# A change to a kernel

A Trainium2 kernel in raw Bass. Each change is traced through the code before it is run; then its result is given, and at the end why.

## The inputs

From the reference program:

~~~python
D_MODEL = 2048
BATCH = 1
SEQ = 256
DEPTH = 1
HEAD_DIM = 128
D_MIX = D_MODEL
POOL_WIDTH = D_MIX // 4
N_POOL_GROUPS = 4
POOL_GROUP_DIM = POOL_WIDTH // N_POOL_GROUPS
POOL_WINDOWS = (2, 4, 8, 16)
ATTN_WIDTH = D_MIX // 2
N_ATTN_HEADS = ATTN_WIDTH // HEAD_DIM
LRU_WIDTH = D_MIX - POOL_WIDTH - ATTN_WIDTH
N_LRU_BLOCKS = 4
LRU_BLOCK_DIM = LRU_WIDTH // N_LRU_BLOCKS
LRU_CONV_WIDTH = 4
LRU_C = 8.0
D_FF = ((8 * D_MODEL // 3 + 255) // 256) * 256
FFN_CONV_WIDTH = 3
Q_BLOCK = 128
N_IN = POOL_WIDTH + 3 * ATTN_WIDTH + N_ATTN_HEADS + 2 * LRU_WIDTH
EPS = 1e-6
DEPTH_2 = 2
CHUNK = 64
N_MEM = 256
N_BRANCH = 4
BRANCH_WIDTH = D_MODEL // 4
N_HEADS = BRANCH_WIDTH // HEAD_DIM
IDX_HEADS = 8
IDX_DIM = 64
TOPK_MAX = 256
ROPE_BASE = 10000.0
W = BRANCH_WIDTH
SPLIT_SIZES = (W, W, W, W, IDX_HEADS * IDX_DIM, IDX_DIM, IDX_HEADS,
               W, W, W, W,
               W, W, W, W,
               W, W,
               N_BRANCH * D_MODEL)
def setup_inputs(seed=0):
    out = dict(first_inputs(seed))
    for name, value in second_inputs(seed + 1).items():
        if name != "x":
            out[name + "_2"] = value
    return out
def setup_inputs(seed=0):
    import zlib
    import numpy as np
    out = dict(_drawn_inputs(seed))
    spreads = {}
    factors = {'lru_conv_b': 4.928,
     'lru_ba': 23.192,
     'lru_bi': 8.0,
     'ffn_conv_b': 7.256,
     'qk_norm_g_2': 8.0,
     'ret_norm_g_2': 5.935,
     'hgrn_norm_g_2': 5.833}
    for name, (base, spread) in spreads.items():
        noise = np.random.default_rng([zlib.crc32(name.encode()), seed]).standard_normal(out[name].shape)
        drawn = base * np.exp(spread * noise) if base else spread * noise
        out[name] = jnp.asarray(drawn.astype(out[name].dtype))
    for name, factor in factors.items():
        out[name] = (out[name] * factor).astype(out[name].dtype)
    return out
~~~

## The kernel

This version passes the check below. Parts that the changes do not touch are left out, as marked.

~~~python
import itertools
from contextlib import ExitStack
import numpy as np
import concourse.bass as bass
from concourse import mybir
F32 = mybir.dt.float32
F32R = mybir.dt.float32r
ALU = mybir.AluOpType
ACT = mybir.ActivationFunctionType
AX = mybir.AxisListType
P = 128
S = 256
TB = S // P
D = 2048
KD = D // P
# ... lines 16 to 19 left out
RING = 4
# ... lines 21 to 25 left out
PARTS = 2
AH = D // PARTS
ADA_RING = 5
ADA_SLOTS = (14, 15, 16, 17, 18, 4, 5, 6, 7)
LAYERS = 2
# ... lines 31 to 49 left out
BEFORE = [max((v for v in range(u) if BANK[FRONT[v]] == BANK[FRONT[u]]), default=None) for u in range(len(FRONT))]
# ... lines 51 to 61 left out
BLOCKS = [q * KD + 2 * s + c for s in range(GT) for q in (1, 0) for c in range(2)]
# ... lines 63 to 66 left out
M_GATE2 = len(BLOCKS)
BLOCKS += [5 * KD + k for k in range(KD)]
CHUNKS = [(n, h) for n in range(len(BLOCKS)) for h in range(PARTS)]
EARLY = PARTS * M_GATE1
ADA_PLACE = [i % len(ADA_SLOTS) if i < EARLY else (i - EARLY) % ADA_RING for i in range(len(CHUNKS))]
# ... lines 72 to 83 left out
def layer_uses():
# ... lines 85 to 91 left out
    for kind, branch, n, tiles in order:
# ... lines 93 to 96 left out
        uses.append(Use(kind, branch, n, at, tiles, acts, dves))
        at += tiles
    assert at == LTILES
# ... lines 100 to 124 left out
NCON = _at
# ... lines 126 to 131 left out
class Steps:
# ... lines 133 to 139 left out
    def enter(self, index, per):
        self.outer.append((self.base, self.count))
        self.base = self.base + self.count + index * per
        self.count = 0
    def leave(self, trips, per):
        assert self.count == per, (self.count, per)
        base, count = self.outer.pop()
        self.base, self.count = base, count + trips * per
def build(nc, t):
    with ExitStack() as ctx:
# ... lines 150 to 165 left out
        con = sb("con_sb", [P, NCON])
# ... lines 167 to 173 left out
        def view(kb, *dims):
            n = int(np.prod(dims))
            assert int(kb * 256) + n <= 19456
# ... lines 177 to 188 left out
        def flat(v):
            names = "abcd"[:len(v.shape) - 1]
            return v.rearrange(f"p {' '.join(names)} -> p ({' '.join(names)})")
# ... lines 192 to 195 left out
        def C(name):
            return con[:, CON[name][0]:CON[name][1]]
# ... lines 198 to 224 left out
        mem_f = view(0, KD, S)
# ... lines 226 to 230 left out
        c_rows = slot(12, PARTS, AH)
# ... lines 232 to 245 left out
        mem_f1 = slot(4, KD, S)
# ... lines 247 to 249 left out
        con1 = con[:, 2 * P:2 * P + NCON1]
# ... lines 251 to 266 left out
        u_tok = view(28, TB, NW)
        g_cv = view(32, 4, S)
        a_f = view(36, 4, S)
        aT_hi = view_r(40, 4, S)
        aT_lo = view_r(44, 4, S)
        aT2_hi = view_r(48, 4, S)
        aT2_lo = view_r(52, 4, S)
        junk = view(36, TB, D)
        U = view(0, 5, TB, NW)
        QK2 = view(20, 2, NH, S)
        PT2 = view(20, NH, TB, S)
        qiT = view(20, 4, S)
        kiT = view(24, S)
        score = view(28, TB, S)
        ki2 = view(30, TB, P)
        small_u = view(31, TB, SMALL)
        br_f = view(32, 4, S)
        m_tmp = view(32, TB, NW)
        rel = view(36, IDX_HEADS, TB, S)
        sg = view(36, NB, TB, NW)
        merged = view(52, TB, D)
        yT_hi = view_r(68, 4, S)
        yT_lo = view_r(72, 4, S)
        mT_hi = view_r(0, KD, S)
        mT_lo = view_r(16, KD, S)
        rows_b = view(28, 2, TB, NW)
        rope_t = view(16, TB, NW)
        PT_b = view(28, NH, TB, S)
        T = [view(0, NH, S), view(16, NH, S), view(20, NH, S), view(24, NH, S)]
        spans = (view(10, NH * S // 4), view(8, NH * S // 2))
        A_c = view(28, NH, TB, S)
        sq_c = view(0, NH * S)
        PT_m = view(24, NH, TB, S)
        def sections_as_scores(kb):
            return view(kb, NH, TB, S)
        vec_in, con_in, late_in, cons1_in, x_in, mem1_in, band_in, fw_in, lw_in = map(
            sem, ("vec_in", "con_in", "late_in", "cons1_in", "x_in", "mem1_in", "band_in", "fw_in", "lw_in"))
        mem_in = [sem(f"mem_in{i}") for i in range(4)]
        ada_in = [sem(f"ada_in{i}") for i in range(len(ADA_SLOTS))]
        ffn_ada_in = [sem(f"ffn_ada_in{i}") for i in range(ADA_RING)]
        raw_in = [sem(f"raw_in{i}") for i in range(RING)]
        out_stored = sem("out_stored")
        hi_done, lo_done, tile_used = map(sem, ("hi_done", "lo_done", "tile_used"))
        evac_act, evac_dve = map(sem, ("evac_act", "evac_dve"))
        dve_step, act_step = map(sem, ("dve_step", "act_step"))
        section = sem("section")
        waited = sem("waited")
        c_in, c_ready, ada_used, bc_ready, mod_taken, mod2_ready = map(
            sem, ("c_in", "c_ready", "ada_used", "bc_ready", "mod_taken", "mod2_ready"))
        hT_hi_done, hm_ready, xr_ready = map(sem, ("hT_hi_done", "hm_ready", "xr_ready"))
        ssq_done, var_done, std_done = map(sem, ("ssq_done", "var_done", "std_done"))
        rows_ready, rowsT_ps, hf_done, hT_ready = map(sem, ("rows_ready", "rowsT_ps", "hf_done", "hT_ready"))
        hss_done, hstd_done, hn_ready = map(sem, ("hss_done", "hstd_done", "hn_ready"))
        T_ps, T_sb = map(sem, ("T_ps", "T_sb"))
        logit_ps, max_done, exp_done, P_T_ps, P_T_sb, o_ps = map(
            sem, ("logit_ps", "max_done", "exp_done", "P_T_ps", "P_T_sb", "o_ps"))
        silu_done, y_ready, y_T_ps, y_T_sb, y_split = map(
            sem, ("silu_done", "y_ready", "y_T_ps", "y_T_sb", "y_split"))
        bc_done = sem("bc_done")
        lam_in, lam_out = map(sem, ("lam_in", "lam_out"))
        zf_ps, zf_in, zf_out, F_ready, F_ps, F_sb, wf_hi_done, wf_ready = map(
            sem, ("zf_ps", "zf_in", "zf_out", "F_ready", "F_ps", "F_sb", "wf_hi_done", "wf_ready"))
        pool_ps, pool_sb = map(sem, ("pool_ps", "pool_sb"))
        lru_ps, lru_act, lru_dve = map(sem, ("lru_ps", "lru_act", "lru_dve"))
        ff_ps, ff_tap, ff_conv, ff_silu, aT_ready = map(
            sem, ("ff_ps", "ff_tap", "ff_conv", "ff_silu", "aT_ready"))
        small_ps, small_sb, idx_ps, idx_sb, rel_ps, rel_sb, rel_used = map(
            sem, ("small_ps", "small_sb", "idx_ps", "idx_sb", "rel_ps", "rel_sb", "rel_used"))
        rope_done, ret_ps, ret_sb = map(sem, ("rope_done", "ret_ps", "ret_sb"))
        K_ready, A_ps, A_sb = map(sem, ("K_ready", "A_ps", "A_sb"))
        merged_ready, mT_ps, mT_hi_done, mT_ready = map(
            sem, ("merged_ready", "mT_ps", "mT_hi_done", "mT_ready"))
        xb_ready, xT_ps, xT_hi_done, hk_ready, rs_ready, fg_in, x_normed = map(
            sem, ("xb_ready", "xT_ps", "xT_hi_done", "hk_ready", "rs_ready", "fg_in", "x_normed"))
        sw_hi_done, sw_ready, smallT_sb = map(sem, ("sw_hi_done", "sw_ready", "smallT_sb"))
        block = ctx.enter_context(nc.Block())
        END_A, END_B, END_C, END_M = range(1, 5)
        PER_END = 4
        A_FF, A_L, A_PER = 13, 13 + 2 * NFF, IN2 + 16
        V_OUT, V_FF, V_L, V_PER = 2, 2 + NB, 2 + NB + NB * NFF, 16 + NB
# ... lines 347 to 360 stand in the diff
            b = BANK[FRONT[u]]
            return pm_all[:, 2:4, :][:, tb, :] if b == 2 else pg[b][:, tb, :]
        AT0, AT = 2, 2
        @block.sync
# ... lines 365 to 396 stand in the diff
                    sp.dma_start(raw[:, g % RING, :],
                                 t["w"][bass.ds(group * GT + g, 1), :, :].rearrange("o p n -> (o p) n")
                                 ).then_inc(raw_in[g % RING], 16)
            with sp.Fori(G_FF, GROUPS) as group:
                tiles(group)
            tiles(GROUPS, count=RING)
            for n in range(NB):
                sp.wait_ge(xb_ready, LAYERS * NB + n + 1)
                sp.dma_start(t["out"][:, :, n * NW:(n + 1) * NW], x[:, :, n * NW:(n + 1) * NW]
                             ).then_inc(out_stored, 16)
            sp.wait_ge(out_stored, 16 * NB)
        @block.gpsimd
        def _(pool):
            pool.wait_ge(zf_ps, 1)
            pool.dma_start(band, t["band"]).then_inc(band_in, 16)
# ... lines 412 to 417 stand in the diff
                    pool.wait_ge(section, END_M)
                pool.dma_start(small_w[:, :], t["small_w"][l]).then_inc(lw_in, 16)
                pool.dma_start(lvec[:, :], t["lvec"][l]).then_inc(lw_in, 16)
                if l == 0:
                    pool.wait_ge(ff_ps, NFF * 4)
                    pool.dma_start(fg_rows, t["final_g"].partition_broadcast(P)).then_inc(fg_in, 16)
        @block.scalar
        def _(act):
            def split(group, tiles, first=False):
                for g in tiles:
                    act.wait_ge(raw_in[g % RING], 16 * (group * (GT // RING) + g // RING + 1))
                    if not first:
                        act.wait_ge(tile_used, group * GT + g - RING + 1)
                    act.activation(w_hi[:, g % RING, :, :].rearrange("p c n -> p (c n)"), raw[:, g % RING, :],
                                   ACT.Copy).then_inc(hi_done, 1)
            def take(group, b, dest, func=ACT.Copy):
                act.wait_ge(tile_used, (group + 1) * GT)
                act.activation(dest, flat(pg[b][:, :, :]), func).then_inc(evac_act, 1)
            def advance(group):
                split(group, range(4, GT))
                split(group + 1, range(4))
            def squares(occ, out):
                for tb in range(TB):
                    act.activation(out[:, tb, :], x[:, tb, :], ACT.Square,
                                   accum_out=ssq[:, tb:tb + 1]).then_inc(ssq_done, 1)
                act.wait_ge(var_done, occ + 1)
                act.activation(rstd, ssq, ACT.Sqrt).then_inc(std_done, 1)
            def head_std(occ, n):
                act.wait_ge(hss_done, occ + 1)
                act.activation(hrs[:, 0:n], hss[:, 0:n], ACT.Sqrt).then_inc(hstd_done, 1)
            def y_transposed(occ, dest, gain=None):
                for q in range(2):
                    act.wait_ge(y_T_ps, occ * 2 + q + 1)
                    for c in range(2):
                        k = 2 * q + c
                        i = act.activation(dest[:, k, :], pm[2 + q][:, c * S:(c + 1) * S], ACT.Copy,
                                           scale=1.0 if gain is None else gain[:, k:k + 1])
                    i.then_inc(y_T_sb, 1)
            def heads_T(value, banks, dest, scale=1.0):
                for i, b in enumerate(banks):
                    act.wait_ge(T_ps, value + i + 1)
                    act.activation(flat(dest[:, 2 * i:2 * i + 2, :]), pm[b][:, :], ACT.Copy,
                                   scale=scale).then_inc(T_sb, 1)
            fed = 0
            front_dest = {"mk0": mk_tok[0], "mv0": mv[:, 0, :, :], "x": Zx, "y": Zy, "p": Zp, "q0": Zq[0], "k0": Zk[0],
                          "v0": Zv[0], "q1": Zq[1], "k1": Zk[1], "v1": Zv[1], "mk1": mk_tok[1], "mv1": mv[:, 1, :, :]}
            front_takes = {F_END[u] - 1 + RING: u for u, name in enumerate(FRONT) if name in front_dest}
            def refill(p, src):
                act.activation(flat(hT_hi[:, 2 * p:2 * p + 2, :]), flat(src), ACT.Copy).then_inc(hT_hi_done, 1)
            def refill_at(g):
                p = g - RING - 88
                if p in (0, 1):
                    act.wait_ge(pool_sb, 4)
                    refill(p, y_pool[:, 2 * p:2 * p + 2, :])
                if p in (2, 3):
                    act.wait_ge(y_T_sb, 2)
                    refill(p, y_b0[:, 2 * p - 4:2 * p - 2, :])
                if p in (4, 5):
                    act.wait_ge(lru_dve, 5)
# ... lines 477 to 483 stand in the diff
                        act.wait_ge(hf_done, GT + p + 1)
                        refill(p, hf_2[:, 2 * p:2 * p + 2, :])
            def upto(t):
                nonlocal fed
                while fed < t:
                    g = fed
                    act.wait_ge(raw_in[g % RING], 16 * (g // RING + 1))
                    if g >= RING:
                        act.wait_ge(tile_used, g - RING + 1)
                    act.activation(w_hi[:, g % RING, :, :].rearrange("p c n -> p (c n)"), raw[:, g % RING, :],
                                   ACT.Copy).then_inc(hi_done, 1)
                    u = front_takes.get(g)
                    if u is not None:
                        act.wait_ge(tile_used, F_END[u])
                        act.activation(flat(front_dest[FRONT[u]]), flat(front_bank(u)), ACT.Copy
                                       ).then_inc(evac_act, 1)
                    refill_at(g)
                    fed += 1
            def rows_T(occ, q, dest, scaled):
                act.wait_ge(rowsT_ps, occ * GT + q + 1)
                for c in range(KC):
                    k = q * KC + c
                    src = pm[q % (4 if scaled else 3)][:, c * S:(c + 1) * S]
                    n = M_FF + 4 * q + c
                    if scaled:
                        i = act.activation(dest[:, k, :], src, ACT.Identity, bias=mod[:, n + 2:n + 3],
                                           scale=mod[:, n:n + 1])
                    else:
                        i = act.activation(dest[:, k, :], src, ACT.Copy)
                i.then_inc(hf_done, 1)
            def attn_at(t, occ, S_, PT):
                def exp(h):
                    act.wait_ge(max_done, occ * NH + h + 1)
                    for tb in range(TB):
                        i = act.activation(S_[:, h, tb, :], S_[:, h, tb, :], ACT.Exp,
                                           bias=nmax[:, 2 * h + tb:2 * h + tb + 1],
                                           accum_out=psum_of[:, 2 * h + tb:2 * h + tb + 1])
                    i.then_inc(exp_done, 1)
                def probs(h):
                    act.wait_ge(P_T_ps, occ * NH + h + 1)
                    act.activation(flat(PT[:, h, :, :]), pm[h][:, :], ACT.Copy).then_inc(P_T_sb, 1)
                upto(t)
                exp(0)
                upto(t + 1)
                exp(1)
                upto(t + 2)
                exp(2)
                probs(0)
                upto(t + 3)
                exp(3)
                probs(1)
                upto(t + 4)
                probs(2)
                upto(t + 5)
                probs(3)
            def broadcast(h, dest, bank):
                act.wait_ge(bc_ready, h + 1)
                at = (h % 2) * AH
                for n in range(2):
                    act.activation(dest[:, at + n * NW:at + (n + 1) * NW],
                                   pm[bank + n][:, :], ACT.Copy).then_inc(bc_done, 1)
            for p in range(4):
# ... lines 546 to 553 stand in the diff
            act.activation(t8[:, 4:12], t8[:, 4:12], ACT.Exp).then_inc(lam_out, 1)
            act.activation(spl[:, 0:4], spl[:, 4:8], ACT.Exp).then_inc(lam_out, 1)
# ... lines 556 to 562 stand in the diff
                if q == 3:
                    head_std(0, 8)
                rows_T(0, q, hf_1, False)
            upto(19)
            heads_T(0, (1, 2), mk_T[:, 0, :, :], scale=V("mk_g")[:, 0:1])
            def refill_mixed(s):
                act.wait_ge(tile_used, 2 * GT + s + 1)
                act.wait_ge(mod_taken, s + 1)
                for c in range(2):
                    k = 2 * s + c
                    act.activation(hT_hi[:, k, :], hf_1[:, k, :], ACT.Identity, bias=mod[:, 4 * s + 2 + c:4 * s + 3 + c],
                                   scale=mod[:, 4 * s + c:4 * s + c + 1])
                for c in range(2):
                    k = 2 * s + c
                    i = act.activation(hf_1[:, k, :], hf_1[:, k, :], ACT.Identity,
                                       bias=mod[:, 4 * s + 2 + c:4 * s + 3 + c],
                                       scale=mod[:, 4 * s + c:4 * s + c + 1])
                i.then_inc(hT_hi_done, 1)
            for s in range(5):
                upto((23, 24, 25, 26, 29)[s])
                refill_mixed(s)
            upto(31)
            head_std(1, 8)
            upto(33)
            refill_mixed(5)
            upto(35)
            act.wait_ge(fw_in, 32)
            act.activation(flat(wf_hi), flat(w_f), ACT.Copy).then_inc(wf_hi_done, 1)
            upto(37)
            heads_T(2, (0, 1), mk_T[:, 1, :, :], scale=V("mk_g")[:, 1:2])
            upto(38)
            refill_mixed(6)
            upto(43)
            refill_mixed(7)
            upto(52)
            act.wait_ge(zf_in, 1)
            act.activation(logf, logf, ACT.Exp).then_inc(zf_out, 1)
            act.wait_ge(zf_out, 1)
            act.activation(logf, logf, ACT.Ln, bias=1.0).then_inc(zf_out, 1)
            upto(54)
            for q in range(2):
                act.wait_ge(lru_ps, q + 1)
                for c in range(2):
                    b = 2 * q + c
                    i = act.activation(X_[:, b, :], pm[2 + q][:, c * S:(c + 1) * S], ACT.Identity,
                                       bias=V("conv_b")[:, b:b + 1], scale=V("conv_w")[:, 4 * b + 3:4 * b + 4])
                i.then_inc(lru_act, 1)
            for q in range(2):
                act.wait_ge(lru_ps, q + 3)
                act.activation(flat(Y_)[:, q * NW:(q + 1) * NW], pm[q][:, :], ACT.Copy).then_inc(lru_act, 1)
            upto(59)
            for q in range(2):
                act.wait_ge(pool_ps, q + 1)
                act.activation(flat(pool_d[:, 2 * q:2 * q + 2, :]), pm[q][:, :],
                               ACT.Copy).then_inc(pool_sb, 1)
            for gate, (dst, bias) in enumerate(((GR, "ba"), (GI, "bi"))):
                upto(61 + gate)
                act.wait_ge(lru_ps, gate + 5)
                for b in range(4):
                    i = act.activation(dst[:, b, :], pm[2 - 2 * gate + b // 2][:, (b % 2) * S:(b % 2 + 1) * S],
                                       ACT.Sigmoid, bias=V(bias)[:, b:b + 1])
                i.then_inc(lru_act, 1)
            upto(65)
            act.wait_ge(F_ps, 1)
            act.activation(flat(F_t), pm[0][:, 0:TB * 8], ACT.Copy, scale=-1.0).then_inc(F_sb, 1)
            act.wait_ge(lru_dve, 2)
            act.activation(flat(A_), flat(GR), ACT.Exp).then_inc(lru_act, 1)
            act.activation(flat(TH), flat(GR), ACT.Tanh, scale=-1.0).then_inc(lru_act, 1)
            upto(66)
            for q in range(2):
                act.wait_ge(pool_ps, q + 3)
                for c in range(2):
                    g = 2 * q + c
                    i = act.activation(y_pool[:, g, :], pm[2 + q][:, c * S:(c + 1) * S], ACT.Copy,
                                       scale=V("pool_scale")[:, g:g + 1])
                i.then_inc(pool_sb, 1)
            upto(69)
            heads_T(4, (0, 1), QK1[:, 0, :, :], scale=SCALE)
            act.wait_ge(lru_dve, 3)
            act.activation(flat(TH), flat(TH), ACT.Sqrt).then_inc(lru_act, 1)
# ... lines 643 to 743 left out
            for l in range(LAYERS):
# ... lines 745 to 767 left out
                def upto(t):
                    nonlocal fed
                    while fed < t:
                        split((tile0 + fed) // GT, (fed % GT,))
                        use = TAKES.get(fed)
                        fed += 1
                        if use is not None:
                            take_use(use)
# ... lines 776 to 902 left out
        def _(pe):
# ... lines 904 to 908 left out
            def group(G, b, lhs, piece=None):
                for g in range(GT):
                    if piece is not None:
# ... lines 912 to 959 left out
            def y_T(occ, rows):
                pe.wait_ge(y_ready, occ + 1)
                transposes(rows, (2, 3), y_T_ps)
            def broadcast(h, bank):
                first = (M_GATE1, M_GATE1 + 8, M_GATE2, M_GATE2 + 8)[h]
                pe.wait_ge(ada_used, PARTS * (first + 8))
# ... lines 966 to 970 left out
            def upto(t):
                nonlocal done
                while done < t:
                    u, j = F_TILES[done]
                    before = BEFORE[u]
                    if j == 0 and before is not None:
                        if FRONT[before].startswith("o"):
                            pe.wait_ge(evac_dve, V_OUT + before - F_OUT + 1)
                        else:
                            pe.wait_ge(evac_act, F_ACTS[before])
                    if j == 0 and FRONT[u] == "p":
                        pe.wait_ge(T_sb, 2)
                    if FRONT[u] == "mk0" and j % 2 == 0:
                        pe.wait_ge(hT_ready, P_MEM0 + j // 2 + 1)
                    if FRONT[u] in ("x", "o0", "mv1"):
                        pe.wait_ge(hT_ready, {"x": P_MIX, "o0": P_Y, "mv1": P_MEM1}[FRONT[u]] + j + 1)
                    pe.wait_ge(lo_done, done + 1)
                    for c in range(KC):
                        k = j * KC + c
                        for tb in range(TB):
                            i = passes(front_bank(u, tb), hT, k, tb, done % RING, c, k == 0, k == KD - 1)
                    i.then_inc(tile_used, 1)
                    done += 1
# ... lines 994 to 1180 left out
                def upto(t):
                    nonlocal done
                    while done < t:
                        u = USE_AT[done]
                        use = USES[u]
                        j = done - use.first
                        b = (l * len(USES) + u) % 2
                        if j == 0:
                            if u < 2:
                                pe.wait_ge(evac_dve, v0 - 1 + u)
                            elif USES[u - 2].kind in ("col", "gate"):
                                pe.wait_ge(evac_act, evac0 + USES[u - 2].acts)
                            else:
                                pe.wait_ge(evac_dve, v0 + USES[u - 2].dves)
                        if use.kind == "branch":
                            lhs = (yT_hi, yT_lo)
                            if j == 0 and use.n == 0:
                                pe.wait_ge(section, end + END_A + use.branch)
                        elif use.kind == "out":
                            lhs = (mT_hi, mT_lo)
                            if use.n == 0 and j % 2 == 0:
                                pe.wait_ge(mT_ready, l * NB + j // 2 + 1)
                        else:
                            lhs = hT
                            if u == 0 and j % 2 == 0:
                                pe.wait_ge(hk_ready, l * NB + j // 2 + 1)
                        pe.wait_ge(lo_done, tile0 + done + 1)
                        for c in range(KC):
                            k = j * KC + c
                            for tb in range(TB):
                                i = passes(pg[b][:, tb, :], lhs, k, tb, done % RING, c, k == 0,
                                           k == use.tiles * KC - 1)
                        i.then_inc(tile_used, 1)
                        done += 1
# ... lines 1215 to 1353 left out
        def _(dve):
# ... lines 1355 to 1361 left out
            def advance(group, weigh=None):
                for i in range(GT):
                    split(group + (i >= 4), ((i + 4) % GT,))
                    if weigh is not None:
# ... lines 1366 to 1386 left out
            def by_head(out, src, scal, n, sem_=None):
                v = lambda a: a.rearrange("p (n d) -> p n d", d=HD)
                i = tt(v(out), v(src), scal.unsqueeze(2).to_broadcast([P, n, HD]), ALU.mult)
                if sem_ is None:
# ... lines 1391 to 1394 left out
            def attn_out(o_value, o, final=None):
                for tb in range(TB):
                    dve.wait_ge(o_ps, o_value + tb + 1)
                    scal = rsum.rearrange("p (h a) -> p a h", a=TB)[:, tb, :]
                    last = tb == 1 and final is not None
                    by_head(o[:, tb, :], pm[tb][:, :], scal, NH, final if last else None)
            dve.sem_inc(evac_dve, 2)
            def weigh(i):
# ... lines 1403 to 1412 left out
                dve.tensor_tensor_reduce(chunk, chunk, c_rows[:, h, :], 1.0, start, ALU.mult, ALU.add,
                                         mod[:, n:n + 1]).then_inc(ada_used, 1)
            def gain_stage(s):
                dve.wait_ge(ada_used, 4 * PARTS * (s + 1))
# ... lines 1417 to 1430 left out
            step.settle()
            tt(spl[:, 4:8], V("lam"), t8[:, 12:16], ALU.min).then_inc(lam_in, 1)
            step(ts(t8[:, 12:16], t8[:, 12:16], 0.0, None, ALU.max))
            fed = 0
            weighs = {}
            for i in range(PARTS * M_GATE2):
                weighs.setdefault(WEIGH_FEEDS[i], []).append(i)
            outs_at = {F_END[F_OUT + n] - 1 + RING: n for n in range(NB)}
            def lower(base, p, src):
                dve.wait_ge(hT_hi_done, base + p + 1)
                k = 2 * p
                tt(flat(hT_lo[:, k:k + 2, :]), flat(src), flat(hT_hi[:, k:k + 2, :]).bitcast(F32), ALU.subtract
                   ).then_inc(hT_ready, 1)
            def refill_at(g):
                p = g - RING - 88
                if p in (0, 1):
                    lower(P_Y, p, y_pool[:, 2 * p:2 * p + 2, :])
                if p in (2, 3):
                    lower(P_Y, p, y_b0[:, 2 * p - 4:2 * p - 2, :])
                if p in (4, 5):
                    lower(P_Y, p, y_lru[:, 2 * p - 8:2 * p - 6, :])
                p = g - RING - 120
                if 0 <= p < GT:
                    lower(P_MEM1, p, mem_f1[:, 2 * p:2 * p + 2, :])
                for p in range(2 * (g - FT), 2 * (g - FT) + 2):
                    if 0 <= p < GT:
                        lower(P_FF, p, hf_2[:, 2 * p:2 * p + 2, :])
            def residual(n):
                dve.wait_ge(tile_used, F_END[F_OUT + n])
                dve.wait_ge(bc_done, 4)
                xs = x[:, :, n * NW:(n + 1) * NW]
                gb = gate_1[:, n * NW:(n + 1) * NW].unsqueeze(1).to_broadcast([P, TB, NW])
                tt(o_tmp, front_bank(F_OUT + n), gb, ALU.mult).then_inc(evac_dve, 1)
                dve.wait_ge(evac_dve, V_OUT + n + 1)
                tt(xs, xs, o_tmp, ALU.add).then_inc(xr_ready, 1)
                dve.wait_ge(xr_ready, n + 1)
            def upto(t):
                nonlocal fed
                while fed < t:
                    g = fed
                    dve.wait_ge(hi_done, g + 1)
                    tt(flat(w_lo[:, g % RING, :, :]), raw[:, g % RING, :],
                       flat(w_hi[:, g % RING, :, :]).bitcast(F32), ALU.subtract).then_inc(lo_done, 1)
                    if g in outs_at:
                        residual(outs_at[g])
                    for i in weighs.get(g, ()):
                        if i == 0:
                            dve.wait_ge(c_ready, 1)
                        weigh(i)
                    refill_at(g)
                    fed += 1
            def mem_squares(l):
                dve.wait_ge(evac_act, F_ACTS[FRONT.index(f"mk{l}")])
                head_squares(flat(mk_tok[l]), flat(mk_sq[l]), 0, 8)
                ts(hss[:, 0:8], hss[:, 0:8], 1.0 / HD, EPS, ALU.mult, ALU.add).then_inc(hss_done, 1)
            def mem_normed(l):
                dve.wait_ge(hstd_done, l + 1)
                step(dve.reciprocal(hrs[:, 0:8], hrs[:, 0:8]))
                step.settle()
                by_head(flat(mk_tok[l]), flat(mk_tok[l]), hrs[:, 0:8], 8, hn_ready)
            def mixed_low(s):
                lower(P_MIX, s, hf_1[:, 2 * s:2 * s + 2, :])
            def lower_4(p, src):
                dve.wait_ge(hT_hi_done, p + 1)
                k = 4 * (p % 4)
                tt(flat(hT_lo[:, k:k + 4, :]), flat(src[:, k:k + 4, :]), flat(hT_hi[:, k:k + 4, :]).bitcast(F32),
                   ALU.subtract).then_inc(hT_ready, 1)
            def attn_at(t, occ, S_, mask, forget):
                for h in range(NH):
                    upto(t + h)
                    dve.wait_ge(logit_ps, occ * NH + h + 1)
                    for tb in range(TB):
                        step(stt(S_[:, h, tb, :], pm[h][:, tb * S:(tb + 1) * S],
                                 F_t[:, tb, forget + h:forget + h + 1], mask[:, tb, :], ALU.add, ALU.add))
                    step.settle()
                    dve.tensor_reduce(nmax[:, 2 * h:2 * h + 2], S_[:, h, :, :], AX.X, ALU.max,
                                      negate=True).then_inc(max_done, 1)
                upto(t + 6)
                dve.wait_ge(exp_done, (occ + 1) * NH)
                step(dve.reciprocal(rsum, psum_of))
# ... lines 1511 to 1517 stand in the diff
            step(dve.memset(F_row, 0.0))
            for tb in range(TB):
                i = ts(diag[:, tb, :], ident, rstd[:, tb:tb + 1], None, ALU.mult)
                if tb == 0:
                    step(i)
                    step.settle()
                else:
                    i.then_inc(rows_ready, 1)
            dve.wait_ge(lam_out, 3)
            step(tt(spl[:, 0:4], spl[:, 0:4], t8[:, 12:16], ALU.add))
            step.settle()
            step(ts(spl[:, 0:4], spl[:, 0:4], -8.0, None, ALU.mult))
            step(tt(t8[:, 0:4], t8[:, 4:8], t8[:, 8:12], ALU.add))
            step.settle()
            step(dve.reciprocal(t8[:, 0:4], t8[:, 0:4]))
            step.settle()
            step(tt(t8[:, 4:8], t8[:, 4:8], t8[:, 0:4], ALU.mult))
            step(tt(t8[:, 8:12], t8[:, 8:12], t8[:, 0:4], ALU.mult))
            step.settle()
            step(tt(lb[:, 0:4], t8[:, 4:8], t8[:, 4:8], ALU.subtract))
            step(tt(lb[:, 4:8], t8[:, 4:8], t8[:, 8:12], ALU.add))
            step.settle()
            step(tt(lb[:, 4:8], lb[:, 4:8], t8[:, 4:8], ALU.subtract))
            upto(14)
            mem_squares(0)
            upto(15)
            mem_normed(0)
            for s in range(4):
                upto(20 + s)
                gain_stage(s)
            for s in range(3):
                upto(24 + s)
                mixed_low(s)
            gain_stage(4)
            upto(27)
            mixed_low(3)
            upto(30)
            mixed_low(4)
            gain_stage(5)
            mem_squares(1)
            upto(32)
            mem_normed(1)
            upto(34)
            mixed_low(5)
            upto(35)
            gain_stage(6)
            upto(36)
            dve.wait_ge(wf_hi_done, 1)
            tt(flat(wf_lo), flat(w_f), flat(wf_hi).bitcast(F32), ALU.subtract).then_inc(wf_ready, 1)
            upto(39)
            mixed_low(6)
            upto(40)
            gain_stage(7)
            upto(44)
            mixed_low(7)
            upto(51)
            dve.wait_ge(fw_in, 32)
            dve.wait_ge(zf_ps, 1)
            step(ts(zf, pm[0][0:8, 0:S], b_f, None, ALU.add))
            step.settle()
            stt(logf, zf, -1.0, zf, ALU.mult, ALU.min).then_inc(zf_in, 1)
            upto(53)
            dve.wait_ge(zf_out, 2)
            step(stt(logf, zf, 0.0, logf, ALU.min, ALU.subtract))
            step.settle()
            dve.tensor_tensor_scan(F_row[0:8, :], ones[0:8, 0:1].to_broadcast([8, S]), logf, 0.0, ALU.mult, ALU.subtract
                                   ).then_inc(F_ready, 1)
            upto(55)
            dve.wait_ge(lru_act, 2)
            for k in (2, 1, 0):
                d = 3 - k
                for b in range(4):
                    src = pm[2 + b // 2][:, (b % 2) * S:(b % 2 + 1) * S]
                    step(stt(X_[:, b, d:], src[:, 0:S - d], V("conv_w")[:, 4 * b + k:4 * b + k + 1],
                             X_[:, b, d:], ALU.mult, ALU.add))
                step.settle()
            dve.sem_inc(lru_dve, 1)
            upto(62)
            dve.wait_ge(lru_act, 5)
            for b in range(4):
# ... lines 1598 to 1629 left out
            attn_out(0, o1, final=y_ready)
            attn_at(97, 1, S1, causal, 4)
            upto(106)
            attn_out(2, o1, final=y_ready)
# ... lines 1634 to 1637 left out
            dve.wait_ge(ada_used, PARTS * M_GATE2)
            scales = mod[:, M_FF:M_GATE2].rearrange("p (s c) -> p s c", c=4)[:, :, 0:2]
# ... lines 1640 to 1679 left out
            G2 = PARTS * M_GATE2
# ... lines 1681 to 1755 left out
            dve.wait_ge(late_in, 16)
# ... lines 1757 to 1768 left out
            for l in range(LAYERS):
# ... lines 1770 to 1799 left out
                def upto(t):
                    nonlocal fed
                    while fed < t:
                        split((tile0 + fed) // GT, (fed % GT,))
                        use = ENDS.get(fed - RING)
                        fed += 1
                        if use is not None and use.kind == "branch":
                            merge(use)
                        elif use is not None and use.kind == "out":
                            add_out(use)
                def attn_at(t, occ, S_, mask):
                    for h in range(NH):
                        upto(t + h)
                        dve.wait_ge(logit_ps, occ * NH + h + 1)
                        for tb in range(TB):
                            src = pm[h][:, tb * S:(tb + 1) * S]
                            if mask is not None:
# ... lines 1817 to 1826 left out
                def branch_out(n, o, z, t):
                    dve.wait_ge(silu_done, l * 4 + n + 1)
                    tt(flat(o), flat(o), flat(z), ALU.mult).then_inc(y_ready, 1)
# ... lines 1830 to 2050 left out
def constants():
    s = np.arange(S)
    con = np.zeros((P, NCON), np.float32)
    def put(name, v):
        con[:, CON[name][0]:CON[name][1]] = np.asarray(v, np.float64).reshape(P, -1)
# ... lines 2056 to 2081 left out
    return con, con1, band.reshape(P, -1)
# ... lines 2083 to 2087 left out
def kernel(**inputs):
# ... lines 2089 to 2095 left out
    memory = [column_tiles(a["w_mem_kv_2"][l]) for l in range(LAYERS)]
    out1 = column_tiles(a["w_out"][0][order])
    stream = [memory[0], memory[1][:GT]]
# ... lines 2099 to 2101 left out
    stream.append(memory[1][GT:])
# ... lines 2103 to 2112 left out
    for l in range(LAYERS):
# ... lines 2114 to 2117 left out
        small.append(part[5].reshape(KD, P, SMALL).transpose(1, 0, 2).reshape(P, -1))
# ... lines 2119 to 2123 left out
        stream.append(column_tiles(a["w_out_2"][l]))
    stream.append(np.zeros((RING, P, KC * NW), np.float32))
# ... lines 2126 to 2137 left out
    con, con1, band = constants()
    arrays = {
        "x": a["x"][0].reshape(TB, P, D).transpose(1, 0, 2),
        "mem_T": a["mem_2"][0].T.reshape(KD, P, S).transpose(1, 0, 2),
# ... lines 2142 to 2149 left out
        "vec": vec, "lvec": lvec, "con": con, "con1": con1, "band": band.reshape(P, TB, 4, S),
# ... lines 2151 to 2159 left out
~~~

## The check

Each version is built for the chip and then run in the instruction-level simulator with its race detector on. The run must end, and the outputs must be finite and agree with the reference within bounds. A version can fail by a data race, a semaphore race, a deadlock, NaN or inf, wrong values, a read of memory that it has not written, or a refusal by the build. The simulator fills memory that was never written with NaN and refuses most reads of bytes that still belong to an earlier tile.

## Change 1, to the kernel above

~~~diff
--- before.py
+++ after.py
@@ -347,14 +347,15 @@
         HN0, HN = 2, 4
         P_MEM0, P_MIX, P_Y, P_MEM1, P_FF = 0, 4, 12, 20, 28
         FRONT_SSQ = TB + TB * NB
-        EARLY_FEEDS = [2 + 38 * i // EARLY for i in range(EARLY)]
-        WEIGH_FEEDS = EARLY_FEEDS + [44 + 87 * n // 96 for n in range(PARTS * M_GATE2 - EARLY)]
+        EARLY_FEEDS = [4 + 36 * i // EARLY for i in range(EARLY)]
+        WEIGH_FEEDS = EARLY_FEEDS + [44 + 68 * n // 80 for n in range(80)] + [112 + 19 * n // 16 for n in range(16)]
+        assert len(WEIGH_FEEDS) == PARTS * M_GATE2
         BY_SP = max(i for i, before in enumerate(ADA_BEFORE) if before is None or before < len(WEIGH_FEEDS) - 12) + 1
         def chunk_turns():
             turns = {}
             for i in range(BY_SP):
                 before = ADA_BEFORE[i]
-                turns.setdefault(min(4, i) if before is None else WEIGH_FEEDS[before] + RING, []).append(i)
+                turns.setdefault(3 + i // 2 if before is None else WEIGH_FEEDS[before] + RING, []).append(i)
             return turns
         CHUNK_TURNS = chunk_turns()
         def front_bank(u, tb=slice(None)):
@@ -365,32 +366,37 @@
         def _(sp):
             def tile(g, index):
                 sp.dma_start(raw[:, g % RING, :], t["w"][index]).then_inc(raw_in[g % RING], 16)
+            def memory(p):
+                sp.dma_start(mem_f[:, 4 * p:4 * p + 4, :], t["mem_T"][:, 4 * p:4 * p + 4, :]).then_inc(mem_in[p], 16)
             for g in range(FT):
                 if g >= RING:
                     sp.wait_ge(lo_done, g - RING + 1)
-                else:
-                    sp.dma_start(mem_f[:, 4 * g:4 * g + 4, :], t["mem_T"][:, 4 * g:4 * g + 4, :]
-                                 ).then_inc(mem_in[g], 16)
+                if g == 0:
+                    memory(0)
                 tile(g, g)
                 if g == 0:
-                    sp.dma_start(flat(c_rows), t["c"].partition_broadcast(P)).then_inc(c_in, 16)
                     sp.dma_start(vec[:, :], t["vec"]).then_inc(vec_in, 16)
                     sp.dma_start(con[:, 0:2 * P], t["con"][:, 0:2 * P]).then_inc(con_in, 16)
+                if g in (1, 3, 5):
+                    memory((g + 1) // 2)
+                if g == 2:
+                    sp.dma_start(flat(c_rows), t["c"].partition_broadcast(P)).then_inc(c_in, 16)
                 for i in CHUNK_TURNS.get(g, ()):
                     if ADA_BEFORE[i] is not None:
                         sp.wait_ge(ada_used, ADA_BEFORE[i] + 1)
                     sp.dma_start(ada_at[ADA_PLACE[i]], t["w_ada"][i]).then_inc(ada_in[ADA_PLACE[i]], 16)
-                if g == 6:
-                    sp.dma_start(x[:, :, :], t["x"]).then_inc(x_in, 16)
-                if g == 26:
+                if g in (7, 8):
+                    sp.dma_start(x[:, g - 7, :], t["x"][:, g - 7, :]).then_inc(x_in, 16)
+                if g == 27:
                     sp.dma_start(b_f, t["b_f"]).then_inc(fw_in, 16)
                     sp.dma_start(small_w[:, 0:KD * 8 + 8 * P], t["front_w"]).then_inc(fw_in, 16)
+                if g == 46:
                     sp.dma_start(con1, t["con1"]).then_inc(cons1_in, 16)
                     sp.dma_start(pool_w, t["pool_w"]).then_inc(cons1_in, 16)
-                if g == 112:
+                if g in (112, 114, 116, 118):
+                    p = (g - 112) // 2
                     sp.wait_ge(y_ready, 2)
-                    sp.dma_start(mem_f1, t["mem_T"]).then_inc(mem1_in, 16)
-                    sp.dma_start(con[:, 2 * P:], t["con"][:, 2 * P:]).then_inc(late_in, 16)
+                    sp.dma_start(mem_f1[:, 4 * p:4 * p + 4, :], t["mem_T"][:, 4 * p:4 * p + 4, :]).then_inc(mem1_in, 16)
             def tiles(group, count=GT):
                 for g in range(count):
                     sp.wait_ge(lo_done, group * GT + g - RING + 1)
@@ -412,6 +418,8 @@
             for i in range(BY_SP, len(CHUNKS)):
                 pool.wait_ge(ada_used, ADA_BEFORE[i] + 1)
                 pool.dma_start(ada_at[ADA_PLACE[i]], t["w_ada"][i]).then_inc(ffn_ada_in[ADA_PLACE[i]], 16)
+            pool.wait_ge(y_ready, 2)
+            pool.dma_start(con[:, 2 * P:], t["con"][:, 2 * P:]).then_inc(late_in, 16)
             pool.wait_ge(lru_ps, 6)
             for l in range(LAYERS):
                 if l:
@@ -477,7 +485,7 @@
                     refill(p, y_lru[:, 2 * p - 8:2 * p - 6, :])
                 p = g - RING - 120
                 if 0 <= p < GT:
-                    act.wait_ge(mem1_in, 16)
+                    act.wait_ge(mem1_in, 16 * (p // 2 + 1))
                     refill(p, mem_f1[:, 2 * p:2 * p + 2, :])
                 for p in range(2 * (g - FT), 2 * (g - FT) + 2):
                     if 0 <= p < GT:
@@ -546,8 +554,8 @@
                 act.wait_ge(mem_in[p], 16)
                 act.activation(flat(hT_hi[:, 4 * p:4 * p + 4, :]), flat(mem_f[:, 4 * p:4 * p + 4, :]), ACT.Copy
                                ).then_inc(hT_hi_done, 1)
-                upto(p + 1)
-                if p == 0:
+                upto(2 * p + 2)
+                if p == 1:
                     act.wait_ge(c_in, 16)
                     act.activation(flat(c_rows), flat(c_rows), ACT.Silu).then_inc(c_ready, 1)
             act.wait_ge(lam_in, 1)
@@ -556,7 +564,7 @@
             act.wait_ge(lam_out, 2)
             act.activation(spl[:, 0:4], spl[:, 0:4], ACT.Ln, bias=1.0).then_inc(lam_out, 1)
             upto(11)
-            act.wait_ge(x_in, 16)
+            act.wait_ge(x_in, 32)
             squares(0, sq_1)
             for q in range(GT):
                 upto(14 + q // 3)
@@ -1511,7 +1519,7 @@
                 step.settle()
             for p in range(4):
                 lower_4(P_MEM0 + p, mem_f)
-                upto(p + 1)
+                upto(2 * p + 2)
             upto(11)
             row_norm(0, TB)
             dve.wait_ge(con_in, 16)
~~~

### Trace

**Step 1. The hunks.**
- Hunk 1 changes `EARLY_FEEDS` and `WEIGH_FEEDS` (the tile after which DVE weighs each ada chunk) and adds an assert. In `chunk_turns`, the first nine chunks move from turn `min(4, i)` to `3 + i // 2`.
- Hunk 2 reorders SP's DMAs. `mem_f` quarters follow tiles 1, 3 and 5, `c_rows` goes to g=2, and `x` is split over g=7 and 8. `front_w` goes to 27, `con1`/`pool_w` to 46, and `mem_f1` becomes four DMAs at 112 to 118, all on `mem1_in`. The late `con` load is removed here.
- Hunk 3 places the late `con` load on the gpsimd queue after `y_ready` 2.
- Hunk 4 makes ACT wait `mem1_in` at 16 * (p // 2 + 1).
- Hunk 5 changes ACT's opening `upto(p + 1)` to `upto(2 * p + 2)`, with the Silu at p == 1.
- Hunk 6 changes the `x_in` wait to 32.
- Hunk 7 changes DVE's opening to `upto(2 * p + 2)`.

**Step 2. Sizes for hunk 1.** `BLOCKS` starts with GT * 4 entries. KD = 16, and `2 * s + c` over s covers it, so GT = 8 and that part has 32 blocks. The definition of `M_GATE1` is left out, but `gain_stage(7)` waits 4 * 2 * 8 = 64 and the old divisor 96 fits a total of 160, so EARLY = 64. The new list then has 64 + 80 + 16 = 160 entries, and the assert `len(WEIGH_FEEDS) == PARTS * M_GATE2` holds with M_GATE2 = 80.

**Step 3. Can the opening stall?** SP at tile g waits `lo_done` g - 3.
- memory(1) follows tile 1 and memory(2) follows tile 3, neither behind a wait. memory(3) follows tile 5, which needs `lo_done` 2.
- DVE's p=0 trip runs `lower_4`, then `upto(2)`, giving `lo_done` 2. Its p=1 trip gives 4, enough for SP's tile 7.
- ACT at p=3 runs `upto(8)`. Tile 7 needs `tile_used` 4, for which PE needs `hT_ready` 2, given by DVE's p=1 trip.
- weigh(0) falls at tile 4 in DVE's p=2 trip and waits `c_ready`. ACT raises that at p=1 after tiles 0 to 3, with `c_in` issued at g=2.

The opening runs through.

**Step 4. Do chunks reach DVE in time?** Chunks 0 and 1 go out at turn 3 and are weighed at tile 4. Chunk 8 goes out at turn 7 and is weighed at 4 + 288 // 64 = 8. Chunk 9 (if it reuses place 0 after chunk 0) goes out at turn 4 + 4 = 8 and is weighed at 9. In the middle, chunk 69 follows chunk 64 (feed 44) at turn 48 and is weighed at 44 + 340 // 80 = 48. For chunk 69, SP's turn 48 waits `lo_done` 45 and `ada_used` 65, both earlier on DVE. Late, chunk 149 follows 144 (feed 112) at turn 116 and is weighed at 112 + 95 // 16 = 117. The supply side has no cycle.

**Step 5. Do DVE's own waits on `ada_used` follow the weighs they count?** `gain_stage(s)` opens with `dve.wait_ge(ada_used, 4 * PARTS * (s + 1))`. `ada_used` rises by one per weigh (`.then_inc(ada_used, 1)`), and weigh(i) runs on DVE itself inside `upto`, after tile `WEIGH_FEEDS[i]`. Stage s therefore needs weigh 8s + 7 already issued. `upto(t)` feeds tiles 0 to t - 1.
- s=0, after `upto(20)`: weigh 7 at 4 + 252 // 64 = 7. Met.
- s=1, after `upto(21)`: weigh 15 at 4 + 540 // 64 = 12. Met.
- s=2, after `upto(22)`: weigh 23 at 4 + 828 // 64 = 16. Met.
- s=3, after `upto(23)`: weigh 31 at 4 + 1116 // 64 = 21. Met.
- s=4, after `upto(26)`: weigh 39 at 4 + 1404 // 64 = 25. Met, with tile 25 the last one fed.
- s=5, after `upto(30)`: weigh 47 at 4 + 1692 // 64 = 4 + 26 = 30. Tile 30 has not been fed.
- s=6, after `upto(35)`: weigh 55 at 4 + 1980 // 64 = 34. It would be met.
- s=7, after `upto(40)`: weigh 63 at 4 + 2268 // 64 = 39. It would be met.

**Step 6. Follow s=5.** The lines run `upto(30)`, `mixed_low(4)`, `gain_stage(5)`, `mem_squares(1)`, `upto(32)`. Before the wait the last tile fed is 29, and 4 + 36 * i // 64 <= 29 holds up to i = 46 (1656 // 64 = 25). That makes 47 weighs, so `ada_used` stops at 47 and the wait asks for 48. The only printed increment of `ada_used` is in `weigh`, on DVE. The next weigh lies in `upto(32)`, behind the wait in the same stream. The old formula gave 2 + 38 * 47 // 64 = 2 + 27 = 29, which is inside `upto(30)`, so the margin there was exactly one tile and the new formula crosses it. DVE blocks itself, `lo_done` stays at 30, and SP, PE and ACT stop behind it. This does not depend on timing.

**Step 7. `mem1_in`.** Four DMAs at 112, 114, 116 and 118 share one semaphore, and ACT waits 16, 32, 48 and 64. No printed line makes SP wait for one before issuing the next. The Trainium skill's DMA page says completion is not FIFO per issuing engine, and that two DMAs in flight on one semaphore can let a partial wait pass early. The 16, 32 and 48 waits can be met by later quarters' increments, a semaphore race. It lies near tile 124, which the run never reaches.

**Step 8. The remaining places.**
- `x_in`: two DMAs, and the wait is for the full total of 32, so mixed increments do no harm.
- Late `con`: gpsimd waits `y_ready` 2 as SP did, and sits after the last ada chunk. The count behind `late_in` is still one DMA.
- `con1` and `pool_w` at 46: the PE and DVE waits on `cons1_in` are left out, so they cannot be checked. The visible pool results come after ACT's `upto(59)` and `upto(66)`.
- `front_w` at 27 precedes its use after ACT's `upto(35)`, which waits `fw_in` 32.

**Step 9. Weighing.** Two faults stand: the self-wait at `gain_stage(5)` near tile 30, certain on every schedule, and the shared-semaphore wait near tile 124, met much later. The forecast is that DVE waits for `ada_used` 48 with 47 given and the run stops in a deadlock.

Verdict before the run: it deadlocks (chance of passing: 3 in 100).

### Result

The version deadlocked.

~~~text
DeadlockException: Deadlock detected!
simulate(): machine quiescent with 46 timeline(s) still parked — deadlock:
  core 0 I-1003: parked on SemWait { wait: SyncWait { sync_type: semaphore, id: 157, ant_name: Some("hss_done"), wait_mode: sem_ge_imm, wait_value: Some(2), wait_reg: None }, receive_overhead_ns: 8 }
  core 0 I-17193: parked on SemWait { wait: SyncWait { sync_type: semaphore, id: 143, ant_name: Some("ada_used"), wait_mode: sem_ge_imm, wait_value: Some(48), wait_reg: None }, receive_overhead_ns: 7 }
  core 0 I-232: parked on SemWait { wait: SyncWait { sync_type: semaphore, id: 133, ant_name: Some("lo_done"), wait_mode: sem_ge_imm, wait_value: Some(31), wait_reg: None }, receive_overhead_ns: 0 }
  core 0 I-4884: parked on SemWait { wait: SyncWait { sync_type: semaphore, id: 133, ant_name: Some("lo_done"), wait_mode: sem_ge_imm, wait_value: Some(31), wait_reg: None }, receive_overhead_ns: 29 }
[cut]
~~~

## Why change 1 failed

Another version passed the same check. Against the failing version:

~~~diff
--- before.py
+++ after.py
@@ -347,7 +347,7 @@
         HN0, HN = 2, 4
         P_MEM0, P_MIX, P_Y, P_MEM1, P_FF = 0, 4, 12, 20, 28
         FRONT_SSQ = TB + TB * NB
-        EARLY_FEEDS = [4 + 36 * i // EARLY for i in range(EARLY)]
+        EARLY_FEEDS = [max(2 + 38 * i // EARLY, 4 + i // 2) for i in range(EARLY)]
         WEIGH_FEEDS = EARLY_FEEDS + [44 + 68 * n // 80 for n in range(80)] + [112 + 19 * n // 16 for n in range(16)]
         assert len(WEIGH_FEEDS) == PARTS * M_GATE2
         BY_SP = max(i for i, before in enumerate(ADA_BEFORE) if before is None or before < len(WEIGH_FEEDS) - 12) + 1
~~~

The vector engine waits for an increment that comes later in its own stream. Stage 5's `dve.wait_ge(ada_used, 4 * PARTS * (s + 1))` asks for 48, and the printed increment of `ada_used` is in `weigh`, on that engine. `upto(30)` feeds tiles 0 to 29. Under `4 + 36 * i // EARLY` with EARLY = 64, weigh 46 falls at tile 29 (1656 // 64 = 25), but weigh 47 falls at tile 30 (1692 // 64 = 26). So 47 increments precede the wait, and the 48th sits in `upto(32)` behind it.

The message agrees: I-17193 is parked on `ada_used` 48. `lo_done` stops at 30, so two instructions, likely on the sync and tensor engines, wait for 31. I-1003 waits for `hss_done` 2, which `mem_squares(1)` would raise after the stuck stage.

In the passing kernel, `2 + 38 * i // EARLY` put weigh 47 at 2 + 27 = 29, inside `upto(30)`. The repair's `max(2 + 38 * i // EARLY, 4 + i // 2)` gives max(29, 27) = 29 again, and keeps the first weighs at tile 4 or later. This cures the order. The rule, an engine cannot pass a wait that only its own later instruction meets, follows from the code. A chip would hang as well, since the order holds under any timing (not run).

The trace in hindsight. The forecast was right, by the true cause. Steps 5 and 6 decided it: weigh 47 at tile 30, 47 increments against 48.

Step 6 slips in "the margin there was exactly one tile": the old feed 29 is the last tile `upto(30)` feeds, so no tile was spare.

Step 4's "The supply side has no cycle" rests on sampled chunks, with `ADA_BEFORE` left out. Step 2 infers EARLY = 64; the stop at 48, with stage 4 already passed, fits that value.

Step 7's second fault, four loads on `mem1_in` with waits at 16, 32 and 48, stays in the passing version, and the check accepted it, so Steps 7 and 9 were wrong to count it as a semaphore race that this check would fail. The DMA page's warning is about two DMAs in flight sharing a semaphore; here ACT's first `mem1_in` wait comes only after its `raw_in` wait for tile 124, a load that SP issues behind all four. Step 8's `cons1_in` users remain unseen.

To carry over. When a schedule formula moves the work that raises a semaphore, recount, for each wait on that semaphore in the same engine's stream, how many increments are issued before it. Check every stage with no spare tile (here stages 4 to 7), not just the first and last.
